# A change to a kernel

A Trainium2 kernel in raw Bass for eight cores. Each change is traced through the code before it is run; then its result is given, and at the end why.

## The inputs

From the reference program:

~~~python
D_MODEL = 2048
BATCH = 4
SEQ = 2048
DEPTH = 1
CHUNK = 64
D_CONV = D_MODEL // 2
CONV_K = 3
D_POOL = D_MODEL // 2
POOL_WINDOWS = (2, 4, 8, 16)
N_POOL_GROUPS = len(POOL_WINDOWS)
POOL_GROUP_W = D_POOL // N_POOL_GROUPS
POOL_GROUP_OUT = D_MODEL // N_POOL_GROUPS
D_FF = ((8 * D_MODEL // 3 + 255) // 256) * 256
D_IN = 3 * D_CONV + D_POOL + 2 * D_MODEL
EPS = 1e-6
kernel_name = "hybrid_shortconv_multipool_gated_block"
def setup_inputs(seed: int = 0) -> dict:
    key = jax.random.key(seed)
    ks = jax.random.split(key, 16)
    f32 = jnp.float32
    L = DEPTH
    nrm = lambda k, shape, fan_in: jax.random.normal(k, shape, f32) * (fan_in ** -0.5)
    return {
        "x": jax.random.normal(ks[0], (BATCH, SEQ, D_MODEL), f32),
        "norm1_g": 1.0 + 0.02 * jax.random.normal(ks[1], (L, D_MODEL), f32),
        "w_in": nrm(ks[2], (L, D_MODEL, D_IN), D_MODEL),
        "b_gate": 0.01 * jax.random.normal(ks[3], (L, 2 * D_MODEL), f32),
        "conv_w": nrm(ks[4], (L, CONV_K, D_CONV), CONV_K),
        "conv_b": 0.01 * jax.random.normal(ks[5], (L, D_CONV), f32),
        "w_a_out": nrm(ks[6], (L, D_CONV, D_MODEL), D_CONV),
        "w_pool": nrm(ks[7], (L, N_POOL_GROUPS, POOL_GROUP_W, POOL_GROUP_OUT), POOL_GROUP_W),
        "pool_scale": 1.0 + 0.02 * jax.random.normal(ks[8], (L, D_MODEL), f32),
        "w_o": nrm(ks[9], (L, D_MODEL, D_MODEL), D_MODEL),
        "norm2_g": 1.0 + 0.02 * jax.random.normal(ks[10], (L, D_MODEL), f32),
        "w_ffn_gate": nrm(ks[11], (L, D_MODEL, D_FF), D_MODEL),
        "w_ffn_up": nrm(ks[12], (L, D_MODEL, D_FF), D_MODEL),
        "w_ffn_down": nrm(ks[13], (L, D_FF, D_MODEL), D_FF),
        "final_g": 1.0 + 0.02 * jax.random.normal(ks[14], (D_MODEL,), f32),
    }
~~~

## The kernel

This version passes the check below. Parts that the changes do not touch are left out, as marked.

~~~python
from contextlib import ExitStack
import numpy as np
import concourse.bass as bass
import concourse.mybir as mybir
from concourse.bass_utils import run_bass_kernel_spmd
F32 = mybir.dt.float32
BF16 = mybir.dt.bfloat16
I32 = mybir.dt.int32
AF = mybir.ActivationFunctionType
ALU = mybir.AluOpType
NCORES = 8
D = 2048
# ... lines 13 to 16 left out
NB = 16
# ... lines 18 to 26 left out
XT = NB * 512
# ... lines 28 to 150 left out
    place, before, held, taken = {}, {}, {}, 0
# ... lines 152 to 168 left out
def sum_plan():
# ... lines 170 to 175 left out
    for n, g in GROUPS:
# ... lines 177 to 181 left out
        last = g == len(groups_of(n)) - 1
        nxt = last and n + 1 in STRASSEN and n + 1 != N_FF0 + NPL
# ... lines 184 to 221 left out
    def up(self, *key):
        self.n += self.step
        self.counts[key] = self.n
        return self.step
    def at(self, *key):
        return self.counts.get(key, self.step)
# ... lines 228 to 231 left out
def build(counts):
# ... lines 233 to 242 left out
    with ExitStack() as es:
# ... lines 244 to 255 left out
        ps = es.enter_context(nc.psum_tensor("ps", [128, 4096], F32))
# ... lines 257 to 259 left out
        VD = signal("vector_done")
        AD = signal("scalar_done")
# ... lines 262 to 265 left out
        LX = [signal("x_landed%d" % i, 16) for i in range(8)]
        LX1 = [signal("residual_landed%d" % i, 16) for i in range(16)]
        LW = [signal("weights_landed%d" % i, 16) for i in range(4)]
        LQ = [[signal("unit%d_part_landed%d" % (n, i), 16) for i in range(4)] for n in range(2)]
# ... lines 270 to 287 left out
        xsv = fa(64.25, 2 * XT).rearrange("p (h b t) -> p h b t", h=2, b=NB)
# ... lines 289 to 296 left out
        xsg = [ba(32, 8192).rearrange("p (b t) -> p b t", t=512), ba(136.5, 8192).rearrange("p (b t) -> p b t", t=512)]
# ... lines 298 to 314 left out
        G1, G2, GF = 80, 96, 112
        def PW(c):
            return prm[:, c:c + 1]
# ... lines 318 to 337 left out
        def actv(slot, op):
            return ba(120 + 7 * slot + AO[op], 512)
        def kq(b, h):
            return ("1" if b < 8 else "2") + str(h + 1)
        def xpiece(h, b):
            return (h * NB + b) // 4
        def first_norm_on_gpsimd(h, b):
            return b % 4 == 3 and h * NB + b != 15
        ring = [("sc1", h, b) for h, b in [(0, b) for b in range(NB)] + [(1, b) for b in range(NB)]
                if first_norm_on_gpsimd(h, b)]
        SQ2 = []
        for j in range(9):
            SQ2 += [(0, j + 7), (1, j + 7), (1, j - 1)] if j else []
            SQ2 += [(0, j)] if j < 8 else []
        SQ2 = [k for k in SQ2 if k not in ((0, 0), (1, 8))]
        ring += [("sq2", h, b) for h, b in SQ2]
        ring += [("sc2", h, b) for h in (1, 0) for b in range(3, NB, 4)]
        TE = {k: i % 2 for i, k in enumerate(ring)}
        TE_BEFORE = {k: ring[i - 2] if i > 1 else None for i, k in enumerate(ring)}
        SQB = [tE[0], tE[1], tS[0], tS[1], tD[0], tD[1]]
        ONES_LAST = (1, 3)
        def sqb(h, b):
            return SQB[((NB - 1) * h + b - 1) % 6]
        def te_free(act, *key):
            was = TE_BEFORE[key]
            if was is None:
                return
            if was == ("sq2", 1, 7):
                sig = MM
            else:
                sig = GD
            act.wait_ge(sig.h, sig.at(*was))
        def last_dn(c):
            n = max(i for i, u in enumerate(UNITS) if u[:2] == ("dn", c))
            return "p", n, 1, 3
        def chunk_of_pair(p):
            return max(c for c in range(NCH) if PAIR0[c] <= p)
        def sync_program(sp):
            sp.dma_start(out=xh, in_=x_d[:, 0:XH]).then_inc(LH.h, LH.up("x"))
# ... lines 377 to 384 stand in the diff
            sp.wait_ge(MM.h, MM.at("p", 31, 0, 1))
            load_residual(sp, 0, 0)
            load_residual(sp, 0, 2)
            sp.wait_ge(MM.h, MM.at("p", 31, 0, 2))
            load_residual(sp, 0, 8)
            sp.wait_ge(MM.h, MM.at("p", 31, 0, 5))
            load_residual(sp, 1, 0)
            sp.wait_ge(MM.h, MM.at("p", 31, 0, 4))
            load_residual(sp, 1, 8)
            sp.wait_ge(MM.h, MM.at("p", 32, 0, 7))
            for h, b0 in ((0, 10), (1, 10), (1, 2), (0, 4)):
                load_residual(sp, h, b0)
            sp.wait_ge(MM.h, MM.at("p", 34, 0, 1))
            for h, b0 in ((0, 12), (1, 12), (1, 4), (0, 6)):
                load_residual(sp, h, b0)
            sp.wait_ge(MM.h, MM.at("p", 36, 0, 1))
            for h, b0 in ((0, 14), (1, 14), (1, 6)):
                load_residual(sp, h, b0)
            for h in range(2):
                for b in range(NB):
                    if b in FINAL_GPSIMD[h]:
                        sp.wait_ge(GD.h, GD.at("out", h, b))
                    else:
                        sp.wait_ge(VD.h, VD.at("out", h, b))
                    sp.dma_start(out=out_v[:, h, b, :], in_=x1v[:, h, b, :]).then_inc(OUT.h, OUT.up(h, b))
            sp.wait_ge(OUT.h, OUT.at(1, NB - 1))
        def load_residual(sp, h, b0):
            s = residual_load(h, b0)
            sp.dma_start(out=x1v[:, h, b0:b0 + 2, :], in_=xv4[:, h, b0:b0 + 2, :]).then_inc(s.h, s.up("x"))
        def residual_load(h, b):
            return LX1[(b % 8) // 2 * 4 + (0 if b < 8 else 2) + h]
        LAST_FACTOR = 0
        FINAL_GPSIMD = [{b - 2 for b in range(2, NB) if b % 4 == 1} | {NB - 1}, {b for b in range(NB) if b % 3 == 2}]
        C11_BY = {"cv": AD, "vb": AD, "b": VD, "gate": AD, "wo": VD, "ff": AD, "dn": AD}
        C12_BY = {"cv": VD, "vb": AD, "b": VD, "gate": AD, "wo": VD, "ff": AD, "dn": VD}
        C21_BY = {"cv": VD, "vb": AD, "b": VD, "gate": AD, "wo": VD, "ff": VD, "dn": VD}
        def run(pe, out, lhs, rhs, ks, first=0, last=None):
            ins = None
            for k in ks:
                ins = pe.matmul(out, lhs(k), rhs(k), start=(k == first), stop=(k == last), skip_group_check=True)
# ... lines 425 to 431 left out
        def weights_ready(pe, n, k):
            if n < 2:
                pe.wait_ge(LQ[n][k // 4].h, LQ[n][k // 4].at("x"))
            else:
                pe.wait_ge(LW[wslot(n)].h, LW[wslot(n)].at(n))
        def plain(pe, n, bks, mv, ks, key):
            weights_ready(pe, n, ks[-1])
            for w, B in enumerate(bks):
                ins = run(pe, bank(B), block_weights(n, w), mv, ks, 0, 15)
            ins.then_inc(MM.h, MM.up("pl", n, *key))
# ... lines 442 to 453 left out
        def xmv(h):
            return lambda k: xsg[h][:, k, :]
# ... lines 456 to 492 left out
        def moving_ready(pe, n, mn, last):
# ... lines 494 to 501 left out
            elif n == 32:
                j = 15 if last else 14
# ... lines 504 to 556 left out
        def halo_of(pe, n):
            kind, idx = UNITS[n]
            if kind == "cv":
                B = 6 + idx % 2
# ... lines 561 to 589 left out
            pe.wait_ge(LE[j % 2].h, LE[j % 2].at(j))
            if (j, half) == (0, 0):
                pe.wait_ge(VD.h, VD.at("c12", 15, 0))
                pe.wait_ge(AD.h, AD.at("v1halo", 14, 1))
            elif half == 0:
                pe.wait_ge(VD.h, VD.at("ya", j - 1, 1))
            else:
                pe.wait_ge(VD.h, VD.at("ya", j, 0))
            run(pe, bank(6), lambda k: wa[:, k, :], lambda k: bu[:, k, half * 512:half * 512 + 512], range(8), 0,
                7).then_inc(MM.h, MM.up("ya", j, half))
        def merge_b(pe, j, half):
            g = j // 4
            wp = exb[j % 2][:, 1024:1280].rearrange("p (k c) -> p k c", k=2)
            if half == 0 and j % 4 == 0:
                pe.wait_ge(VD.h, VD.at("pl", 2 * g + 1))
            if (j, half) == (0, 0):
                pe.wait_ge(VD.h, VD.at("halo", 13))
            elif half == 0:
                pe.wait_ge(VD.h, VD.at("yb", j - 1, 1))
            else:
                pe.wait_ge(VD.h, VD.at("yb", j, 0))
            run(pe, bank(7), lambda k: wp[:, k, :],
                lambda k: plv[g // 2][:, 2 * (g % 2) + k, half * 512:half * 512 + 512], range(2), 0, 1).then_inc(
                MM.h, MM.up("yb", j, half))
        def tensor_program(pe):
            pe.wait_ge(VD.h, VD.at("warmz"))
            for _ in range(24):
                pe.matmul(bank(5), warmz[:, 0:128], warmz, start=True, stop=True)
            pe.wait_ge(VD.h, VD.at("fold", 3))
            ones_sum(pe, bank(7)[:, 0:16], sqh[:, 0:16], True, True).then_inc(MM.h, MM.up("hss"))
            for _ in range(28):
                pe.matmul(bank(5), warmz[:, 0:128], warmz, start=True, stop=True)
            for q in range(4):
                pe.wait_ge(VD.h, VD.at("xs", 0, 4 * q + 3))
                plain(pe, 0, (0, 1), xmv(0), range(4 * q, 4 * q + 4), (0, q))
                for b in (4 * q + 1, 4 * q + 3):
                    pe.wait_ge(VD.h, VD.at("sqp", b))
                    ones_sum(pe, bank(6), sqr[b % 5], b == 1, b == NB - 1).then_inc(MM.h, MM.up("ss", 0, b))
            pe.wait_ge(VD.h, VD.at("halo"))
# ... lines 629 to 643 stand in the diff
            halo_rows(pe, 2, 6)
            pe.wait_ge(VD.h, VD.at("se", 1, 0, 2))
            plain(pe, 2, (2, 3), hmv(0), range(16), (0,))
            pe.wait_ge(VD.h, VD.at("se", 0, 1, 2))
            plain(pe, 3, (4, 5), hmv(0), range(16), (0,))
            pe.wait_ge(VD.h, VD.at("sc1", 1, 14))
            pe.wait_ge(GD.h, GD.at("sc1", 1, 15))
            plain(pe, 2, (0, 1), hmv(1), range(16), (1,))
            pe.wait_ge(AD.h, AD.at("vb0", 1, 0))
            plain(pe, 3, (2, 3), hmv(1), range(16), (1,))
            for n in range(4, 16):
                period(pe, n, 0, behind={0: lambda e, n=n: halo_of(e, n)})
            for j in range(16):
                behind = None
                if j:
                    behind = {1: lambda e, j=j: merge_a(e, j - 1, 0), 2: lambda e, j=j: merge_b(e, j - 1, 0),
                              4: lambda e, j=j: merge_a(e, j - 1, 1), 5: lambda e, j=j: merge_b(e, j - 1, 1)}
                period(pe, 16 + j, 0, behind=behind)
            first_output_unit(pe)
            for n in range(33, 40):
                period(pe, n, 0, early=n == 33)
            last_products(pe, 39, 0)
            pe.wait_ge(VD.h, VD.at("c12", 38, 0))
            for k0, k1 in ((0, 7), (8, 15), (7, 8), (15, 16)):
                pe.wait_ge(AD.h, AD.at("xg", k1 - 1))
                plain(pe, 40, (0, 1), xgm, range(k0, k1), (0, k0))
            pe.wait_ge(GD.h, GD.at("sq2", 0, 15))
            ones_sum(pe, bank(6), S2[:, 0, :], True, True).then_inc(MM.h, MM.up("ss2", 0))
            pe.wait_ge(GD.h, GD.at("sq2", 1, 15))
            ones_sum(pe, bank(7), S2[:, 1, :], True, False).then_inc(MM.h, MM.up("ss2", 1))
            pe.wait_ge(AD.h, AD.at("sq2", 1, 7))
            ones_sum(pe, bank(7), tE[TE["sq2", 1, 7]], False, True).then_inc(MM.h, MM.up("sq2", 1, 7))
            pe.wait_ge(VD.h, VD.at("c12", 39, 0))
            plain(pe, 41, (2, 3), xgm, range(16), (0,))
            plain(pe, 42, (4, 5), xgm, range(16), (0,))
            pe.wait_ge(VD.h, VD.at("fu", 0))
            for k0 in range(0, 16, 4):
                pe.wait_ge(VD.h, VD.at("sc2", 1, k0 + 2))
                pe.wait_ge(GD.h, GD.at("sc2", 1, k0 + 3))
                plain(pe, 40, (0, 1), nmv(1), range(k0, k0 + 4), (1, k0))
            pe.wait_ge(VD.h, VD.at("fu", 1))
            plain(pe, 41, (2, 3), nmv(1), range(16), (1,))
            pe.wait_ge(VD.h, VD.at("fu", 2))
            plain(pe, 42, (4, 5), nmv(1), range(16), (1,))
            pe.wait_ge(VD.h, VD.at("act", 0, 1))
            plain(pe, 43, (0, 1), nmv(1), range(16), (1,))
            pe.wait_ge(VD.h, VD.at("sc2", 0, 14))
            pe.wait_ge(GD.h, GD.at("sc2", 0, 15))
            plain(pe, 43, (6, 7), nmv(0), range(12), (0, 0))
            product(pe, 44, 0, 1)
            plain(pe, 43, (6, 7), nmv(0), range(12, 16), (0,))
# ... lines 695 to 758 left out
        def first_norm_sum(v, i):
            if i == 0:
                v.wait_ge(MM.h, MM.at("pl", 1, 0, 3))
                v.wait_ge(GD.h, GD.at("sc1", 1, 7))
                v.wait_ge(VD.h, VD.at("sc1", 1, 6))
            elif i == 1:
                v.wait_ge(GD.h, GD.at("sc1", 1, 15))
                v.wait_ge(VD.h, VD.at("sc1", 1, 14))
                v.wait_ge(VD.h, VD.at("h", 0, 1))
            elif i == 2:
                v.wait_ge(VD.h, VD.at("se", 1, 1, 2))
                v.wait_ge(VD.h, VD.at("h", 1, 1))
            else:
                v.wait_ge(MM.h, MM.at("pl", 3, 1))
                v.wait_ge(VD.h, VD.at("h", 0, 1))
            for k in range(2):
                pair_sums(v, Hv, k, BSPEC[i], ("h", i, k))
# ... lines 776 to 786 left out
        def weight_sum(v, n, i):
            name, a, c, op = ASPEC[i]
            v.wait_ge(LW[wslot(n)].h, LW[wslot(n)].at(n))
            if n >= 16 and i == 2:
                v.wait_ge(VD.h, VD.at("w", n, 0))
            else:
                was = SUM_BEFORE[n, i]
                if was is not None:
                    m = was[0]
                    v.wait_ge(MM.h, MM.at("p", m, len(groups_of(m)) - 1, PROD_OF[ASPEC[was[1]][0]]))
                elif n >= 16:
                    v.wait_ge(MM.h, MM.at("p", 11, 0, 4))
                if i == 1:
                    v.wait_ge(VD.h, VD.at("w", n, 0))
                elif i == 3:
                    v.wait_ge(VD.h, VD.at("w", n, 1))
            v.tensor_tensor(out=weight(n, name), in0=weight(n, a), in1=weight(n, c), op=op).then_inc(
                VD.h, VD.up("w", n, i))
# ... lines 805 to 825 left out
        def conv_tap(v, j, k):
# ... lines 827 to 831 left out
            v.scalar_tensor_tensor(out=R3[s], in0=R2[s][:, 16 - k:1040 - k], scalar=PW((24 + 16 if k == 1 else 32) + j),
# ... lines 833 to 869 left out
        def spare_work(v, n, g, s):
            for what in SUMS[n, g][s]:
                if what[0] == "w":
                    weight_sum(v, what[1], what[2])
# ... lines 874 to 879 left out
                else:
                    first_norm_sum(v, what[1])
# ... lines 882 to 892 left out
        def gated_b(v, j, half):
# ... lines 894 to 900 left out
            v.scalar_tensor_tensor(out=sg, in0=bank(7), scalar=PW(64 + j), in1=sg, op0=ALU.mult,
# ... lines 902 to 1032 left out
            if merge is not None:
                gated_a(v, merge, 0)
            spare_work(v, n, g, 1)
            if prev is not None:
                third_block(v, *prev)
            if merge is not None:
                gated_b(v, merge, 0)
                merged(v, merge, 0)
            spare_work(v, n, g, 2)
            if prev is not None:
                second_block(v, *prev)
            if merge is not None:
                gated_a(v, merge, 1)
            spare_work(v, n, g, 3)
            if merge is not None:
                gated_b(v, merge, 1)
                merged(v, merge, 1)
            first_block(v, n, g)
            spare_work(v, n, g, 4)
        def last_blocks(v, n, g):
            difference(v, n, g)
            fourth_block(v, n, g)
            third_block(v, n, g)
            second_block(v, n, g)
        def scale_for_first(v, h, b):
            v.wait_ge(LX[xpiece(h, b)].h, LX[xpiece(h, b)].at("x"))
            v.tensor_scalar(out=xsg[h][:, b, :], in0=xsv[:, h, b, :], scalar1=PW(G1 + b), scalar2=None,
                            op0=ALU.mult).then_inc(VD.h, VD.up("xs", h, b))
        def first_norm(v, h, b):
            if first_norm_on_gpsimd(h, b):
                return
            v.wait_ge(AD.h, AD.at("r", h))
            v.scalar_tensor_tensor(out=Hv[kq(b, h)][:, b % 8, :], in0=xsv[:, h, b, :], scalar=PW(G1 + b),
                                   in1=bank(6 + h), op0=ALU.mult, op1=ALU.mult).then_inc(VD.h, VD.up("sc1", h, b))
        def second_norm(v, h):
            v.wait_ge(AD.h, AD.at("r2", h))
            for b in range(NB):
                if b % 4 != 3:
                    v.scalar_tensor_tensor(out=Mv[kq(b, h)][:, b % 8, :], in0=x1v[:, h, b, :], scalar=PW(G2 + b),
# ... lines 1072 to 1078 stand in the diff
            if was is not None:
                v.wait_ge(VD.h, VD.at("se", *was, 2))
            for k, B in enumerate((Bc, Bv)):
                v.tensor_tensor(out=tD[k], in0=bank(B), in1=S1[:, half, :], op=ALU.mult).then_inc(
                    VD.h, VD.up("se", s, half, k))
            v.wait_ge(VD.h, VD.at("se", s, half, 1))
            v.tensor_tensor(out=R2e[s][:, 16 + half * 512:528 + half * 512], in0=tD[0], in1=tD[1],
                            op=ALU.mult).then_inc(VD.h, VD.up("se", s, half, 2))
        def first_halo_in(v, s, B, o):
            if s:
                v.wait_ge(VD.h, VD.at("hcv", 0))
            v.wait_ge(MM.h, MM.at("halo", s))
            if s:
                v.wait_ge(AD.h, AD.at("v1halo", 2, 1))
            v.tensor_scalar(out=hc16[:, :], in0=bank(B)[:, o:o + 16], scalar1=1.0, scalar2=None,
                            op0=ALU.mult).then_inc(VD.h, VD.up("hc", s))
            v.wait_ge(VD.h, VD.at("hc", s))
            v.tensor_tensor(out=R2e[s][:, 0:16], in0=bank(B)[:, o + 16:o + 32], in1=hc16[:, :],
                            op=ALU.mult).then_inc(VD.h, VD.up("hcv", s))
        def second_pair(v, q):
            b = 4 * q + 3
            v.wait_ge(AD.h, AD.at("sq", 1, b))
            v.tensor_tensor(out=sqr[b % 5], in0=sqr[b % 5], in1=sqr[(b - 1) % 5], op=ALU.add).then_inc(
                VD.h, VD.up("sqq", b))
        def first_conv_taps(v, s, half):
            o = R3e[s][:, half * 512:half * 512 + 512]
            a, b = 16 + half * 512, 528 + half * 512
            v.wait_ge(AD.h, AD.at("c0", s, half))
            v.scalar_tensor_tensor(out=o, in0=R2e[s][:, a - 2:b - 2], scalar=PW(32 + s), in1=o, op0=ALU.mult,
                                   op1=ALU.add).then_inc(VD.h, VD.up("tap0", s, half, 2))
            v.wait_ge(VD.h, VD.at("tap0", s, half, 2))
            v.scalar_tensor_tensor(out=o, in0=R2e[s][:, a - 1:b - 1], scalar=PW(40 + s), in1=o, op0=ALU.mult,
                                   op1=ALU.add).then_inc(VD.h, VD.up("tap0", s, half, 1))
        def first_bu(v, half, banks):
            v.wait_ge(MM.h, MM.at("pl", 3, half))
            if half == 0:
                v.wait_ge(GD.h, GD.at("sc1", 1, 15))
            for j, B in enumerate(banks):
                v.wait_ge(VD.h, VD.at("tap0", j, half, 1))
                v.tensor_tensor(out=bu[:, j, half * 512:half * 512 + 512], in0=bank(B),
                                in1=R3e[j][:, half * 512:half * 512 + 512], op=ALU.mult).then_inc(
                    VD.h, VD.up("bu", j, half))
        def ff_unnormed(v, f, Bg, Bu, p):
            last = {0: (40, 0, 15), 1: (41, 0), 2: (42, 0)}[f]
            v.wait_ge(MM.h, MM.at("pl", *last))
# ... lines 1124 to 1131 left out
            v.tensor_tensor(out=actv(slot_of(f // 2), "11" if f % 2 == 0 else "21"), in0=tS[p], in1=tD[p],
                            op=ALU.mult).then_inc(VD.h, VD.up("act", f, 0))
        def ff_normed(v, f, h, Bu, p):
            v.wait_ge(AD.h, AD.at("silu", f, h))
            v.tensor_tensor(out=actv(slot_of(f // 2), ("1" if f % 2 == 0 else "2") + str(h + 1)), in0=bank(Bu),
                            in1=tS[p], op=ALU.mult).then_inc(VD.h, VD.up("act", f, h))
        def final_vector(v, h, b):
            if b in FINAL_GPSIMD[h]:
                return
            v.wait_ge(AD.h, AD.at("rf" if h else "SF", h))
            x = x1v[:, h, b, :]
            v.scalar_tensor_tensor(out=x, in0=x, scalar=PW(GF + b), in1=bank(LAST_FACTOR if h else 6), op0=ALU.mult,
                                   op1=ALU.mult).then_inc(VD.h, VD.up("out", h, b))
        def last_residual(v, h, b):
            v.wait_ge(MM.h, MM.at("dl", h, b, KL - 1))
            add_residual(v, h, b, bank(last_banks()[h * NB + b]), ("dl", h, b))
        def vector_program(v):
            v.memset(warmz, 0.0).then_inc(VD.h, VD.up("warmz"))
            v.memset(ones[:, :], 1.0).then_inc(VD.h, VD.up("ones"))
            for i, w in enumerate((128, 64, 32, 16)):
                if i == 0:
                    v.wait_ge(AD.h, AD.at("sqh"))
                else:
                    v.wait_ge(VD.h, VD.at("fold", i - 1))
                v.tensor_tensor(out=sqh[:, 0:w], in0=sqh[:, 0:w], in1=sqh[:, w:2 * w], op=ALU.add).then_inc(
                    VD.h, VD.up("fold", i))
            v.wait_ge(LC.h, LC.at("x"))
            v.tensor_tensor(out=xh3, in0=xh3, in1=prm[:, G1:G1 + 16].unsqueeze(2).to_broadcast([128, 16, 16]),
                            op=ALU.mult).then_inc(VD.h, VD.up("xh"))
            v.wait_ge(VD.h, VD.at("xh"))
            v.wait_ge(AD.h, AD.at("rh"))
            v.tensor_tensor(out=hTh, in0=xh3, in1=rh[:, :].unsqueeze(1).to_broadcast([128, 16, 16]),
                            op=ALU.mult).then_inc(VD.h, VD.up("halo"))
            for q in range(4):
                for b in range(4 * q, 4 * q + 4):
                    scale_for_first(v, 0, b)
                for b in (4 * q + 1, 4 * q + 3):
                    v.wait_ge(AD.h, AD.at("sq", 0, b))
# ... lines 1170 to 1212 stand in the diff
            spare_work(v, 32, 0, 0)
            gated_a(v, 15, 0)
            fourth_block(v, 31, 0)
            spare_work(v, 32, 0, 1)
            gated_b(v, 15, 0)
            merged(v, 15, 0)
            gated_b(v, 15, 1)
            gated_a(v, 15, 1)
            merged(v, 15, 1)
            for i in (1, 3, 2):
                merge_sum(v, 15, i)
            spare_work(v, 32, 0, 2)
            spare_work(v, 32, 0, 3)
            first_block(v, 32, 0)
            spare_work(v, 32, 0, 4)
            for n in range(33, 40):
                group(v, n, 0)
            last_blocks(v, 39, 0)
            second_norm(v, 1)
            ff_unnormed(v, 0, 0, 1, 0)
            ff_unnormed(v, 1, 2, 3, 1)
            ff_unnormed(v, 2, 4, 5, 0)
            second_norm(v, 0)
            ff_normed(v, 0, 1, 1, 0)
            ff_normed(v, 1, 1, 3, 1)
            second_norm_sum(v, 0)
            ff_normed(v, 2, 1, 5, 0)
            second_norm_sum(v, 1)
            for i in range(2):
                weight_sum(v, 44, i)
            ff_normed(v, 3, 1, 1, 1)
            second_norm_sum(v, 3)
            weight_sum(v, 44, 2)
            second_norm_sum(v, 2)
            ff_normed(v, 3, 0, 7, 1)
            weight_sum(v, 44, 3)
            for n, g in GROUPS:
                if n >= 44:
# ... lines 1251 to 1263 left out
        def factor(a, B, S, h, first, key):
            a.wait_ge(MM.h, MM.at(*first))
            a.activation(out=bank(B), in_=bank(B), func=AF.Ln, scale=1.0 / D, bias=EPS).then_inc(
                AD.h, AD.up("ln" + key, h))
            a.wait_ge(AD.h, AD.at("ln" + key, h))
            a.activation(out=S[:, h, :], in_=bank(B), func=AF.Exp, scale=-0.5).then_inc(AD.h, AD.up("S" + key, h))
            a.wait_ge(AD.h, AD.at("S" + key, h))
            a.activation(out=bank(B), in_=bank(B), func=AF.Exp, scale=-0.5).then_inc(
                AD.h, AD.up("r" if key == "1" else "r" + key, h))
        def first_square(a, h, b):
            a.wait_ge(LX[xpiece(h, b)].h, LX[xpiece(h, b)].at("x"))
            if (h, b) == (1, 0):
                a.activation(out=S1[:, 1, :], in_=xsv[:, h, b, :], func=AF.Square).then_inc(AD.h, AD.up("sq", h, b))
# ... lines 1277 to 1291 left out
            a.activation(out=sqr[b % 5], in_=xsv[:, h, b, :], func=AF.Square).then_inc(AD.h, AD.up("sq", h, b))
        def first_norm_gain(a, h, b):
# ... lines 1294 to 1296 left out
            a.activation(out=tE[TE["sc1", h, b]], in_=xsv[:, h, b, :], func=AF.Copy, scale=PW(G1 + b)).then_inc(
# ... lines 1298 to 1309 left out
        def first_conv(a, s, half):
            a.wait_ge(VD.h, VD.at("se", s, half, 2))
            a.activation(out=R3e[s][:, half * 512:half * 512 + 512], in_=R2e[s][:, 16 + half * 512:528 + half * 512],
                         func=AF.Identity, scale=PW(48 + s), bias=PW(56 + s)).then_inc(AD.h, AD.up("c0", s, half))
# ... lines 1314 to 1320 left out
        def conv_first_tap(a, j, n):
            s = j % 2
            a.wait_ge(VD.h, VD.at("c12", n, 0))
            a.activation(out=R3[s], in_=R2[s][:, 16:1040], func=AF.Identity, scale=PW(48 + j),
                         bias=PW(56 + j)).then_inc(AD.h, AD.up("ct", j))
# ... lines 1326 to 1375 left out
        def residual_square(a, h, b, done):
            a.wait_ge(VD.h, VD.at(*done))
            if h == 0:
                a.activation(out=xgv[:, b, :], in_=x1v[:, 0, b, :], func=AF.Copy, scale=PW(G2 + b)).then_inc(
# ... lines 1380 to 1386 left out
        def behind_third(a, n, g):
# ... lines 1388 to 1393 left out
            elif kind == "gate":
# ... lines 1395 to 1397 left out
                a.activation(out=gtB[p], in_=bank(Z), func=AF.Sigmoid, bias=PW(16 + u[1])).then_inc(
                    AD.h, AD.up("c21", n, g))
                a.wait_ge(VD.h, VD.at("g", n, g))
                a.activation(out=tD[p], in_=tD[p], func=AF.Sigmoid, bias=PW(16 + u[1])).then_inc(
# ... lines 1402 to 1404 left out
        def behind_second(a, n, g):
# ... lines 1406 to 1413 left out
            elif kind == "gate":
# ... lines 1415 to 1417 left out
                a.activation(out=tS[p], in_=bank(Y), func=AF.Sigmoid, bias=PW(u[1])).then_inc(
# ... lines 1419 to 1432 left out
        def behind_first(a, n, g):
# ... lines 1434 to 1447 left out
            if kind == "gate":
                a.activation(out=tE[p], in_=bank(X), func=AF.Sigmoid, bias=PW(u[1])).then_inc(
# ... lines 1450 to 1487 left out
        def second_norm_gain(a, h):
            for b in range(3, NB, 4):
                te_free(a, "sc2", h, b)
                a.activation(out=tE[TE["sc2", h, b]], in_=x1v[:, h, b, :], func=AF.Copy, scale=PW(G2 + b)).then_inc(
                    AD.h, AD.up("sc2", h, b))
        def ff_silu(a, f, h, B, p, last, was):
            a.wait_ge(MM.h, MM.at("pl", *last))
# ... lines 1495 to 1502 left out
                i = (NB - 1) * h + b - 1 - 6
                if i >= 0:
                    was = divmod(i, NB - 1)
                    was = (was[0], was[1] + 1)
                    if was[1] >= NB - ONES_LAST[was[0]]:
                        a.wait_ge(MM.h, MM.at("sqf", *was))
                    else:
                        a.wait_ge(GD.h, GD.at("sqf", *was))
                a.activation(out=sqb(h, b), in_=x, func=AF.Square).then_inc(AD.h, AD.up("sqf", h, b))
            if h == 1 and b in FINAL_GPSIMD[1]:
                a.wait_ge(AD.h, AD.at("sqf", h, b))
                final_gain(a, h, b)
        def final_factor(a, h):
            B = bank(6 + h)
            a.wait_ge(MM.h, MM.at("sqf", h, NB - 1))
            a.activation(out=B, in_=B, func=AF.Ln, scale=1.0 / D, bias=EPS).then_inc(AD.h, AD.up("lnf", h))
            a.wait_ge(AD.h, AD.at("lnf", h))
            if h == 0:
                a.activation(out=B, in_=B, func=AF.Exp, scale=-0.5).then_inc(AD.h, AD.up("rf", h))
                a.wait_ge(AD.h, AD.at("rf", h))
                a.copy(out=SF[:, h, :], in_=B).then_inc(AD.h, AD.up("SF", h))
            else:
                a.wait_ge(VD.h, VD.at("dl", 1, NB - 1))
                a.activation(out=bank(LAST_FACTOR), in_=B, func=AF.Exp, scale=-0.5).then_inc(AD.h, AD.up("rf", h))
                a.activation(out=SF[:, h, :], in_=B, func=AF.Exp, scale=-0.5).then_inc(AD.h, AD.up("SF", h))
        def final_gain(a, h, b):
            if b in FINAL_GPSIMD[h]:
                x = x1v[:, h, b, :]
                a.activation(out=x, in_=x, func=AF.Copy, scale=PW(GF + b)).then_inc(AD.h, AD.up("fs", h, b))
        def scalar_program(a):
            a.wait_ge(LH.h, LH.at("x"))
            a.activation(out=sqh, in_=xh, func=AF.Square).then_inc(AD.h, AD.up("sqh"))
            a.wait_ge(MM.h, MM.at("hss"))
            a.activation(out=rh[:, :], in_=bank(7)[:, 0:16], func=AF.Ln, scale=1.0 / D, bias=EPS).then_inc(
                AD.h, AD.up("lnh"))
            a.wait_ge(AD.h, AD.at("lnh"))
            a.activation(out=rh[:, :], in_=rh[:, :], func=AF.Exp, scale=-0.5).then_inc(AD.h, AD.up("rh"))
            for b in range(NB):
                first_square(a, 0, b)
# ... lines 1542 to 1551 stand in the diff
                    first_norm_gain(a, 0, 4 * q + 3)
            factor(a, 7, S1, 1, ("ss", 1, 15), "1")
            for b in range(3, NB, 4):
                first_norm_gain(a, 1, b)
            pool_halo(a, 2)
            first_values(a, 0, (2, 3))
            for half in range(2):
                for s in range(2):
                    first_conv(a, s, half)
            first_values(a, 1, (0, 1))
            for n in range(4, 40):
                group_scalar(a, n, 0)
            behind_third(a, 39, 0)
            behind_second(a, 39, 0)
            factor(a, 7, S2, 1, ("sq2", 1, 7), "2")
            factor(a, 6, S2, 0, ("ss2", 0), "2")
            second_norm_gain(a, 1)
            for f in range(3):
                a.wait_ge(VD.h, VD.at("fg", f))
                a.activation(out=tD[f % 2], in_=tD[f % 2], func=AF.Silu).then_inc(AD.h, AD.up("silu0", f))
            second_norm_gain(a, 0)
            ff_silu(a, 0, 1, 0, 0, (40, 1, 12), (2, 0))
            ff_silu(a, 1, 1, 2, 1, (41, 1), (1, 0))
            ff_silu(a, 2, 1, 4, 0, (42, 1), (0, 1))
            ff_silu(a, 3, 1, 0, 1, (43, 1), (1, 1))
            seed_second_bank(a, 44, 0)
            ff_silu(a, 3, 0, 6, 1, (43, 0), (3, 1))
            for n, g in GROUPS:
                if n >= 44:
                    group_scalar(a, n, g)
                if n == N_DL - 1:
                    behind_third(a, n, g)
                    behind_second(a, n, g)
            for b in range(NB):
                last_square(a, 0, b)
            for b in range(NB):
                if b == 1:
                    final_factor(a, 0)
                last_square(a, 1, b)
# ... lines 1591 to 1595 left out
        def load_weights(g, n):
            if n >= len(UNITS):
                return
            off, sz = JOFF[UNITS[n]]
            m = before_in_slot(n)
            if n in (4, 5):
                g.wait_ge(MM.h, MM.at("pl", 0, 1, 3) if n == 4 else MM.at("halo", 1))
            elif 2 <= m < 4:
                g.wait_ge(MM.h, MM.at("pl", m, 1))
            elif m >= 4:
                if 40 <= m < 44:
                    g.wait_ge(MM.h, MM.at("pl", m, *((1, 12) if m == 40 else (0,) if m == 43 else (1,))))
                else:
                    g.wait_ge(MM.h, MM.at("p", m, len(groups_of(m)) - 1, 4))
                    g.wait_ge(VD.h, VD.at("w", m, 3))
            g.dma_start(out=ba(RAW[wslot(n)], sz), in_=wpack[:, off:off + sz]).then_inc(
                LW[wslot(n)].h, LW[wslot(n)].up(n))
        def load_behind(g, m):
            for n in range(m + 3, m + 5):
                if n < len(UNITS) and n != N_DL + 3 and n > 7 and before_in_slot(n) == m:
                    load_weights(g, n)
        def load_part(g, n, q):
            off = JOFF[UNITS[n]][0] + 1024 * q
            g.dma_start(out=ba(RAW[n], 1024, 1024 * q), in_=wpack[:, off:off + 1024]).then_inc(
                LQ[n][q].h, LQ[n][q].up("x"))
# ... lines 1621 to 1642 left out
            for b in range(3, NB, 4):
                g.wait_ge(AD.h, AD.at("sc2", h, b))
                g.tensor_tensor(out=Mv[kq(b, h)][:, b % 8, :], in0=tE[TE["sc2", h, b]], in1=S2[:, h, :],
                                op=ALU.mult).then_inc(GD.h, GD.up("sc2", h, b))
        def add_square(g, h, b):
            g.wait_ge(AD.h, AD.at("sq2", h, b))
            order = [k for k in SQ2 if k[0] == h]
            i = order.index((h, b))
            if i:
                g.wait_ge(GD.h, GD.at("sq2", *order[i - 1]))
            g.tensor_tensor(out=S2[:, h, :], in0=S2[:, h, :], in1=tE[TE["sq2", h, b]], op=ALU.add).then_inc(
                GD.h, GD.up("sq2", h, b))
        def add_last_square(g, h, b):
            if 0 < b < NB - ONES_LAST[h]:
                g.wait_ge(AD.h, AD.at("sqf", h, b))
                if b > 1:
                    g.wait_ge(GD.h, GD.at("sqf", h, b - 1))
                g.tensor_tensor(out=SF[:, h, :], in0=SF[:, h, :], in1=sqb(h, b), op=ALU.add).then_inc(
                    GD.h, GD.up("sqf", h, b))
        def wo_add(g, n):
            j = block_of(n, 0)
            g.wait_ge(residual_load(1, j + 8).h, residual_load(1, j + 8).at("x"))
            g.wait_ge(VD.h, VD.at("f", n, 0))
            x = x1v[:, 1, j + 8, :]
            g.tensor_tensor(out=x, in0=tD[PAR[n, 0]], in1=x, op=ALU.add).then_inc(GD.h, GD.up("r", n, 0))
        def down_fourth(g, n, i):
            g.wait_ge(VD.h, VD.at("g", n, i))
            x = x1v[:, 1, block_of(n, i) + 8, :]
            g.tensor_tensor(out=x, in0=tD[PAR[n, i]], in1=x, op=ALU.add).then_inc(GD.h, GD.up("c22", n, i))
        def down_first(g, n, i):
            g.wait_ge(AD.h, AD.at("c11", n, i))
            x = x1v[:, 0, block_of(n, i), :]
            g.tensor_tensor(out=x, in0=tE[PAR[n, i]], in1=x, op=ALU.add).then_inc(GD.h, GD.up("c11", n, i))
        def final_gpsimd(g, h, b):
            if b in FINAL_GPSIMD[h]:
                x = x1v[:, h, b, :]
                g.wait_ge(AD.h, AD.at("SF", h))
                g.wait_ge(AD.h, AD.at("fs", h, b))
# ... lines 1681 to 1697 stand in the diff
                first_norm_factor(g, 1, b)
            load_weights(g, 6)
            load_weights(g, 7)
            for n in range(5, 32):
                load_behind(g, n - 1)
                if n in (13, 14):
                    load_mix(g, n - 13)
                elif n > 16:
                    load_mix(g, n - 16 + 1)
            for n in range(32, 40):
                j = n - 32
                if j:
                    wo_add(g, n - 1)
                if j > 1:
                    add_square(g, 0, j - 1)
                load_behind(g, n - 1)
                if j:
                    add_square(g, 0, j + 7)
                    if j > 1:
                        add_square(g, 1, j + 7)
                    add_square(g, 1, j - 1)
            wo_add(g, 39)
            add_square(g, 0, 7)
            load_behind(g, 39)
            add_square(g, 0, 15)
            add_square(g, 1, 15)
            second_norm_factor(g, 1)
            load_behind(g, 40)
            load_behind(g, 41)
            second_norm_factor(g, 0)
            load_behind(g, 42)
            load_behind(g, 43)
            for n, i in GROUPS:
                if n >= 45:
                    prev = prev_of(n, i)
                    if prev is not None and UNITS[prev[0]][0] == "dn":
                        down_fourth(g, *prev)
                    if i == 0:
                        load_behind(g, n - 1)
# ... lines 1737 to 1752 left out
        def _(sp):
            sync_program(sp)
# ... lines 1755 to 1767 left out
def make_in_maps(inputs):
    f = lambda a: np.ascontiguousarray(np.asarray(a, dtype=np.float32))
    x = f(inputs["x"])
    B, S, _ = x.shape
# ... lines 1772 to 1798 left out
    in_maps, (B, S) = make_in_maps(inputs)
# ... lines 1800 to 1804 left out
~~~

## The check

Each version is built for the chip and then run in the instruction-level simulator with its race detector on. The run must end, and the outputs must be finite and agree with the reference within bounds. A version can fail by a data race, a semaphore race, a deadlock, NaN or inf, wrong values, a read of memory that it has not written, or a refusal by the build. The simulator fills memory that was never written with NaN and refuses most reads of bytes that still belong to an earlier tile.

## Change 1, to the kernel above

~~~diff
--- before.py
+++ after.py
@@ -377,8 +377,10 @@
             sp.dma_start(out=prm[:, :], in_=prm_d[:, :]).then_inc(LC.h, LC.up("x"))
             for q in range(8):
                 h, b0 = divmod(q * 4, NB)
-                if q > 2:
-                    sp.wait_ge(LX[q - 3].h, LX[q - 3].at("x"))
+                if q > 1:
+                    sp.wait_ge(LX[q - 2].h, LX[q - 2].at("x"))
+                if q in (4, 5):
+                    sp.wait_ge(LQ[1][2 * q - 8].h, LQ[1][2 * q - 8].at("x"))
                 sp.dma_start(out=xsv[:, h, b0:b0 + 4, :], in_=x_d[:, XH + q * 2048:XH + (q + 1) * 2048]).then_inc(
                     LX[q].h, LX[q].up("x"))
             sp.dma_start(out=pos_sb[:, :], in_=pos16[:, :]).then_inc(LP.h, LP.up("x"))
@@ -629,15 +631,16 @@
             halo_rows(pe, 0, 7)
             for q in range(4):
                 plain(pe, 1, (2, 3), xmv(0), range(4 * q, 4 * q + 4), (0, q))
+            for q in range(4):
                 pe.wait_ge(VD.h, VD.at("xs", 1, 4 * q + 3))
-                pe.wait_ge(AD.h, AD.at("xs", 1, 4 * q + 1))
+                pe.wait_ge(AD.h, AD.at("xs", 1, 4 * q + 2))
                 plain(pe, 0, (4, 5), xmv(1), range(4 * q, 4 * q + 4), (1, q))
                 if q:
                     second_ones(pe, q - 1)
-            pe.wait_ge(VD.h, VD.at("se", 0, 0, 2))
-            plain(pe, 1, (0, 1), xmv(1), range(8), (1, 0))
+                else:
+                    pe.wait_ge(VD.h, VD.at("se", 0, 0, 2))
+                plain(pe, 1, (0, 1), xmv(1), range(4 * q, 4 * q + 4), (1, q))
             second_ones(pe, 3)
-            plain(pe, 1, (0, 1), xmv(1), range(8, 16), (1, 1))
             pe.wait_ge(VD.h, VD.at("sc1", 0, 15))
             pe.wait_ge(GD.h, GD.at("sc1", 0, 11))
             halo_rows(pe, 1, 6, 64)
@@ -1072,7 +1075,7 @@
                                            in1=bank(6 + h), op0=ALU.mult, op1=ALU.mult).then_inc(
                         VD.h, VD.up("sc2", h, b))
         def first_conv_in(v, s, half, Bc, Bv):
-            last = {(0, 0): (0, 0, 3), (1, 0): (1, 0, 3), (0, 1): (0, 1, 3), (1, 1): (1, 1, 1)}[s, half]
+            last = {(0, 0): (0, 0, 3), (1, 0): (1, 0, 3), (0, 1): (0, 1, 3), (1, 1): (1, 1, 3)}[s, half]
             was = {(0, 0): None, (1, 0): (0, 0), (0, 1): (1, 0), (1, 1): (0, 1)}[s, half]
             v.wait_ge(MM.h, MM.at("pl", *last))
             v.wait_ge(AD.h, AD.at("S1", half))
@@ -1170,43 +1173,42 @@
                     v.tensor_tensor(out=sqr[b % 5], in0=sqr[b % 5], in1=sqr[(b - 1) % 5], op=ALU.add).then_inc(
                         VD.h, VD.up("sqp", b))
             first_halo_in(v, 0, 7, 0)
+            for b in range(3):
+                first_norm(v, 0, b)
             for q in range(4):
-                for b in (0, 2, 3):
+                for b in (0, 3):
                     scale_for_first(v, 1, 4 * q + b)
                 if q:
                     second_pair(v, q - 1)
-                if q == 1:
+                    for b in range(4 * q, 4 * q + 3):
+                        first_norm(v, 0, b)
+                else:
                     first_conv_in(v, 0, 0, 0, 1)
-                for b in ((0, 1), (2,), (4, 5, 6), (8, 9, 10))[q]:
-                    first_norm(v, 0, b)
             second_pair(v, 3)
-            for b in range(12, 16):
-                first_norm(v, 0, b)
+            first_norm(v, 0, 15)
             first_conv_in(v, 1, 0, 2, 3)
-            for b in range(8):
-                first_norm(v, 1, b)
             first_conv_in(v, 0, 1, 4, 5)
             first_conv_in(v, 1, 1, 0, 1)
-            for b in range(8, 16):
+            for b in range(16):
                 first_norm(v, 1, b)
+            for i in range(2):
+                first_norm_sum(v, i)
+            for i in range(2):
+                weight_sum(v, 4, i)
+            first_halo_in(v, 1, 6, 64)
+            for s in range(2):
+                first_conv_taps(v, s, 0)
+            first_bu(v, 0, (4, 5))
+            for s in range(2):
+                first_conv_taps(v, s, 1)
+            first_bu(v, 1, (2, 3))
+            first_norm_sum(v, 2)
             v.wait_ge(LP.h, LP.at("x"))
             for g, w in enumerate(POOL_W):
                 v.tensor_scalar(out=cnt_sb[:, g * 16:(g + 1) * 16], in0=pos_sb[:, :], scalar1=float(w), scalar2=None,
                                 op0=ALU.min).then_inc(VD.h, VD.up("cnt", g))
             v.wait_ge(VD.h, VD.at("cnt", 3))
             v.reciprocal(out=inv_sb[:, :], in_=cnt_sb[:, :]).then_inc(VD.h, VD.up("inv"))
-            first_halo_in(v, 1, 6, 64)
-            first_conv_taps(v, 0, 0)
-            first_conv_taps(v, 1, 0)
-            first_norm_sum(v, 0)
-            first_bu(v, 0, (4, 5))
-            first_norm_sum(v, 1)
-            for i in range(2):
-                weight_sum(v, 4, i)
-            first_conv_taps(v, 0, 1)
-            first_conv_taps(v, 1, 1)
-            first_norm_sum(v, 2)
-            first_bu(v, 1, (2, 3))
             for n in range(4, 32):
                 group(v, n, 0)
             difference(v, 31, 0)
@@ -1542,10 +1544,10 @@
             factor(a, 6, S1, 0, ("ss", 0, 15), "1")
             a.wait_ge(LC.h, LC.at("x"))
             for q in range(4):
-                b = 4 * q + 1
                 a.wait_ge(LX[4 + q].h, LX[4 + q].at("x"))
-                a.activation(out=xsg[1][:, b, :], in_=xsv[:, 1, b, :], func=AF.Copy, scale=PW(G1 + b)).then_inc(
-                    AD.h, AD.up("xs", 1, b))
+                for b in (4 * q + 1, 4 * q + 2):
+                    a.activation(out=xsg[1][:, b, :], in_=xsv[:, 1, b, :], func=AF.Copy, scale=PW(G1 + b)).then_inc(
+                        AD.h, AD.up("xs", 1, b))
                 for b in range(4 * q, 4 * q + 4):
                     first_square(a, 1, b)
                 if q < 3:
@@ -1681,17 +1683,19 @@
                 g.tensor_tensor(out=x, in0=x, in1=SF[:, h, :], op=ALU.mult).then_inc(GD.h, GD.up("out", h, b))
         def gpsimd_program(g):
             for q in range(4):
+                if q > 1:
+                    g.wait_ge(LX[q - 2].h, LX[q - 2].at("x"))
                 load_part(g, 0, q)
             g.wait_ge(LX[2].h, LX[2].at("x"))
             for q in range(4):
                 load_part(g, 1, q)
-            g.wait_ge(LX[5].h, LX[5].at("x"))
-            load_weights(g, 2)
-            load_weights(g, 3)
             for q in range(4):
                 second_squares(g, q)
                 if q < 3:
                     first_norm_factor(g, 0, 4 * q + 3)
+                if q < 2:
+                    g.wait_ge(LX[5 + q].h, LX[5 + q].at("x"))
+                    load_weights(g, 2 + q)
             load_weights(g, 4)
             load_weights(g, 5)
             for b in range(3, NB, 4):
~~~

### Trace

1. The diff in order.
   - Sync: the x pieces pace on LX[q-2] instead of LX[q-3], and pieces 4 and 5 also wait for LQ[1][0] and LQ[1][2].
   - Tensor: the unit 1 half-0 products (banks 2, 3) get their own loop. Unit 0 half 1 (banks 4, 5) and unit 1 half 1 (banks 0, 1) alternate by quarter. The MM keys ("pl",1,1,q) now have q = 0..3, and the AD wait moves to block 4q+2.
   - `first_conv_in`: the (1,1) entry becomes (1,1,3).
   - Vector: block 4q+2 of xsg[1] leaves; the first norms, conv, sums, weight sums and pool counts are reordered.
   - Scalar: two blocks of xsg[1] per quarter.
   - GpSimd: two new LX waits in the unit 0 parts; units 2 and 3 load inside the squares loop behind LX[5] and LX[6].

2. Sync and GpSimd loads: can the DMA waits form a cycle? Sync q=0 and 1 issue freely; q=2 waits LX[0], q=3 waits LX[1]. GpSimd issues unit 0 parts 0 and 1, waits LX[0] and LX[1] for parts 2 and 3, then LX[2], then issues unit 1. Sync q=4 waits LX[2] and LQ[1][2·4-8=0]; q=5 waits LX[3] and LQ[1][2]. Those parts need only LX[0], LX[1] and LX[2], so there is no cycle. Each semaphore gets one increment of 16, so no other DMA can meet these waits. LX[5] and LX[6] need only earlier pieces, so loads 2 and 3 proceed. They start later than before, so their destinations are no less free than they were.

3. xsg[1] production: is every block covered before PE reads it? For q=0 vector writes blocks 0 and 3 (`for b in (0, 3)`), scalar writes 1 and 2. PE waits `VD.at("xs", 1, 4 * q + 3)` and `AD.at("xs", 1, 4 * q + 2)`. Both counters rise in queue order, so blocks 0 and 1 are also covered. For q=3 these are 12 and 15 on vector, 13 and 14 on scalar. Scalar waits LX[4+q] and, after `factor(a, 6, ...)`, LC. The factor also waits MM ss(0,15), after the warm-up matmuls. Closed on the printed lines; the left-out address map cannot be compared.

4. PSUM groups in the alternating loop. `plain` runs with first=0 and last=15, so quarter 0 carries start at k=0 and quarter 3 stop at k=15. Banks 4/5 and 0/1 are different banks, and the Trainium skill's PSUM page confines the clear to the written bank, so interleaving does not spoil either sum. Before unit 1 enters banks 0 and 1, PE waits se(0,0,2), which follows both reads of those banks by `first_conv_in(v, 0, 0, 0, 1)`. The `else` branch does this at q=0, and later quarters follow in PE order.

5. Does that wait deadlock? PE at q=0 needs se(0,0,2). Vector reaches it after `first_halo_in`, first norms 0 to 2, and scales 0 and 3. Its inputs are pl(0,0,3), halo 0, AD r(0) and S1(0), all earlier on PE or scalar, and LX[4] for the scales. Nothing there needs unit 0 half 1. Closed.

6. The sqr ring of five. Scalar at q=2 squares block 8 into sqr[3], last used by block 3. The consumer is second_ones(0), on PE at q=1 after plain(0,(1,1)). That needs xs(1,6), which scalar issues at the start of q=1, and second_pair(0), which needs sq(1,3). At q=3, block 12 reuses sqr[2] from block 7, freed by second_ones(1) at PE q=2; it needs xs(1,10), issued before scalar's q=2 squares. second_ones(3) follows the last unit 1 quarter, and second_pair(3) precedes vector's first wait on a half-1 conv product. The lines of `second_ones` are left out; the order shown closes no cycle.

7. Bank 7: `first_halo_in(v, 0, 7, 0)` reads it and second_ones(0) later writes it. PE first waits VD xs(1,7), a later VD count than hcv(0), so the reads are finished.

8. First norms of half 0: blocks 0-2 before the loop, then 4-6, 8-10, 12-14, then 15; 3, 7 and 11 are GpSimd's by `first_norm_on_gpsimd`. Block 15 stays last, so PE's VD sc1(0,15) and GD sc1(0,11) still release bank 6 for `halo_rows(pe, 1, 6, 64)`. Moving them ahead of the half-1 scales removes no semaphore wait on PE.

9. The key change: ("pl",1,1,1) used to mean the end of unit 1 and now means k up to 7. `first_conv_in` (1,1) was updated to (1,1,3). Printed `load_weights` uses ("pl",0,1,3) and halo 1 for units 4 and 5, both intact; halo 1 still follows all of unit 1. `first_norm_sum` 0 uses ("pl",1,0,3), still present, and it ends the xsg[0] reads.

10. Half-1 norms now follow all conv inputs. First conv (1,1) waits pl(1,1,3), which PE reaches without them. PE's later half-1 unit 2 overwrites banks 0 and 1 after VD sc1(1,14); vector's se(1,1,*) precede that count now, so the bank is free. Banks 2/3 are guarded by se(1,0,2), banks 4/5 by se(0,1,2).

11. Do the earlier sums lose a wait? Sums 0 and 1 formerly ran behind c0 and pl(3,0). They now wait GD sc1(1,7), VD sc1(1,6), then GD sc1(1,15), VD sc1(1,14) and h(0,1), and vector has already observed pl(1,1,3). Thus xsg and xsv readers have completed. Sum 2 keeps se(1,1,2) and h(1,1), and now stands behind pl(3,1).

12. weight_sum(4, 0 and 1) now precede halo 1 and pl(3,0). They wait LW for unit 4, and i=1 waits w(4,0). GpSimd load 4 needs pl(0,1,3); load 5 needs halo 1, which needs sc1(0,15) and sc1(0,11), both earlier. So vector's wait is met. The sum destination's earlier tenant is in left-out lines; GD sc1(1,15) and VD sc1(1,14), observed just before, cover the readers of xsv, S1 and tE in the norm.

13. Conv tail: taps wait c0, which waits se; scalar reaches it after first_norm_gain, `pool_halo(a, 2)` and first_values, served by PE units 2 and halo 2. first_bu(0) waits pl(3,0); first_bu(1) waits pl(3,1), whose vb0 wait is on scalar. Counts and `inv` move later but still precede `group(v, 4, 0)`. The left-out `pool_halo` lines show no need of `inv`.

14. Forecast: no fault follows from the printed lines. The riskiest new access is unit 1's early quarter in banks 0 and 1, closed by se(0,0,2); next is the earlier weight and norm sums, whose destinations are only partly visible. A race there is the remaining possibility.

Verdict before the run: it passes the check (chance of passing: 77 in 100).

### Result

The version passed the check. It also gave the right result on a Trainium2 chip.

## Why change 1 passed

A near version failed with a data race:

~~~text
PsumBankConflict: PSUM bank conflict (core 0): PE WRITE(ps) and the earlier DVE READ(ps) both use PSUM bank 0, partitions 0-31, and nothing orders them: the earlier instruction is DVE instruction #81 and engine PE is only synchronized with DVE instructions through #80.
Prior Instruction I-2274 : DVE TensorTensor out=[dt.float32@arena_set+49664:[[52224, 128], [1, 512]]] in=[dt.float32@ps_set:[[4096, 128], [1, 512]], dt.float32@arena_set+13824:[[52224, 128], [1, 512]]] op=AluOpType.mult  update:S[vector_done]++1
[cut]
~~~

From that version to this one:

~~~diff
--- before.py
+++ after.py
@@ -1189,7 +1189,7 @@
             first_conv_in(v, 1, 0, 2, 3)
             first_conv_in(v, 0, 1, 4, 5)
+            first_conv_in(v, 1, 1, 0, 1)
             for b in range(16):
                 first_norm(v, 1, b)
-            first_conv_in(v, 1, 1, 0, 1)
             for i in range(2):
                 first_norm_sum(v, i)
~~~

The closest place is the reuse of banks 0 and 1. `first_conv_in(v, 1, 1, 0, 1)` reads them, and PE then overwrites them with `plain(pe, 2, (0, 1), hmv(1), range(16), (1,))`. PE names no `se` count of that conv. Its only vector wait is `pe.wait_ge(VD.h, VD.at("sc1", 1, 14))`, so the conv must stand before that norm in the vector program.

In the near version the conv stood after the norm loop. Counting `vector_done` increments there: 62 through `first_norm(v, 0, 15)`, 68 after the convs (1,0) and (0,1), then 12 vector norms of half 1, so `sc1(1,14)` is 80. The conv's first read of bank 0 is increment 81. The message gives exactly that: a `mult` reading `ps`, DVE #81, with PE synchronized only through #80. The part of the message shown does not print the PE instruction, but the first PE write to bank 0 after the wait for count 80 is the unit 2 product.

In this version the conv takes 69 to 71 and `sc1(1,14)` becomes 83, so the same wait covers it. The rule comes from the code and the message: a count wait covers only increments at or below it. The PSUM page adds that two engines on one bank and quadrant at once collide.

The trace in hindsight. The forecast was right. Step 10 decided it: `se(1,1,*)` precede the awaited `sc1(1,14)`; step 14 ranked a different access, banks 0/1 behind `se(0,0,2)`, as riskiest.

Step 11, "Sums 0 and 1 formerly ran behind c0 and pl(3,0)": sum 0 stood before `first_bu(v, 0, (4, 5))`, so only sum 1 followed pl(3,0). Step 11, "Thus xsg and xsv readers have completed": at sum 0 only GD `sc1(1,7)` is awaited, so scalar gains of blocks 11 and 15 may still read xsv.

Step 13's "The left-out `pool_halo` lines show no need of `inv`" rests on unseen lines. Step 2's "LX[5] and LX[6] need only earlier pieces" leaves out that sync also waits for LQ[1][0] and LQ[1][2] before those pieces; GpSimd issues both parts before its squares loop, so there is still no cycle. Step 8 lets GD `sc1(0,11)` help release bank 6, but GpSimd cannot access PSUM; the VD count covers the reads of that bank. Steps 3, 6, 12 and 14 also leaned on left-out addresses or bodies. The pass settles those doubts for the simulator; the chip run gave the right result.

To carry over. When reads of a PSUM bank are moved past other work on the same engine, recount whether the count that the next writer awaits still lies after those reads. A wait that names a different instruction of that same engine protects them only by its place in program order.
